# Reordering the RG-LRU mixer (convolution during input projection, memory cross-attention earlier, new scratch layout) and the kernel's start-up order

A Trainium2 kernel in raw Bass for eight cores, reviewed for correctness before it was run.

## The reference

~~~python
import jax, jax.numpy as jnp
from jax import lax
import numpy as np
D_MODEL = 1024
BATCH = 8
SEQ = 4096
DEPTH = 2
N_MEM = 256
HEAD_DIM = 64
MIX_HEADS = 12
MIX_WIDTH = MIX_HEADS * HEAD_DIM
MEM_HEADS = 4
MEM_WIDTH = MEM_HEADS * HEAD_DIM
CAT_WIDTH = MIX_WIDTH + MEM_WIDTH
D_FF = 2816
CONV_WIDTH = 4
LRU_C = 8.0
BLOCK_Q = 128
NORM_EPS = 1e-6
F32 = jnp.float32
kernel_name = "hybrid_rglru_fox_macaron_memxattn"
def rmsnorm(x, g):
    xf = x.astype(F32)
    y = xf * lax.rsqrt(jnp.mean(xf * xf, axis=-1, keepdims=True) + NORM_EPS)
    return (y * g.astype(F32)).astype(x.dtype)
def swiglu(x, w_in, w_out):
    gate, up = jnp.split(x @ w_in, 2, axis=-1)
    return (jax.nn.silu(gate) * up) @ w_out
def memory_keys_values(mem, norm_g, w_kv, k_norm_g):
    B, N, _ = mem.shape
    k, v = jnp.split(rmsnorm(mem, norm_g) @ w_kv, 2, axis=-1)
    k = rmsnorm(k.reshape(B, N, MEM_HEADS, HEAD_DIM), k_norm_g)
    v = v.reshape(B, N, MEM_HEADS, HEAD_DIM)
    return k, v
def memory_cross_attention(q, mk, mv):
    B, S = q.shape[:2]
    s = jnp.einsum('bshd,bnhd->bhsn', q, mk, preferred_element_type=F32) * (HEAD_DIM ** -0.5)
    p = jax.nn.softmax(s, axis=-1)
    o = jnp.einsum('bhsn,bnhd->bshd', p.astype(mv.dtype), mv)
    return o.reshape(B, S, MEM_WIDTH)
def causal_depthwise_conv(u, w, b):
    S = u.shape[1]
    up = jnp.pad(u, ((0, 0), (CONV_WIDTH - 1, 0), (0, 0)))
    y = b
    for tap in range(CONV_WIDTH):
        y = y + up[:, tap:tap + S] * w[tap]
    return y
def _linear_recurrence_combine(c1, c2):
    a1, b1 = c1
    a2, b2 = c2
    return a1 * a2, a2 * b1 + b2
def rg_lru(xc, w_rg, b_rg, w_ig, b_ig, lam):
    B, S, W = xc.shape
    xh = xc.reshape(B, S, MIX_HEADS, HEAD_DIM)
    r = jax.nn.sigmoid(jnp.einsum('bshi,hij->bshj', xh, w_rg).reshape(B, S, W) + b_rg).astype(F32)
    gi = jax.nn.sigmoid(jnp.einsum('bshi,hij->bshj', xh, w_ig).reshape(B, S, W) + b_ig).astype(F32)
    log_a = -LRU_C * r * jax.nn.softplus(-lam.astype(F32))
    a = jnp.exp(log_a)
    bx = jnp.sqrt(-jnp.expm1(2.0 * log_a)) * (gi * xc.astype(F32))
    _, hs = lax.associative_scan(_linear_recurrence_combine, (a, bx), axis=1)
    return hs.astype(xc.dtype)
def forgetting_attention(q, k, v, f_logit, b_f, q_g, k_g):
    B, S, _ = q.shape
    q = rmsnorm(q.reshape(B, S, MIX_HEADS, HEAD_DIM), q_g).transpose(0, 2, 1, 3)
    k = rmsnorm(k.reshape(B, S, MIX_HEADS, HEAD_DIM), k_g).transpose(0, 2, 1, 3)
    v = v.reshape(B, S, MIX_HEADS, HEAD_DIM).transpose(0, 2, 1, 3)
    log_f = jax.nn.log_sigmoid(f_logit.astype(F32) + b_f.astype(F32))
    cum = jnp.cumsum(log_f, axis=1).transpose(0, 2, 1)
    nb = S // BLOCK_Q
    q_blocks = q.reshape(B, MIX_HEADS, nb, BLOCK_Q, HEAD_DIM).transpose(2, 0, 1, 3, 4)
    c_blocks = cum.reshape(B, MIX_HEADS, nb, BLOCK_Q).transpose(2, 0, 1, 3)
    key_pos = jnp.arange(S)
    scale = HEAD_DIM ** -0.5
    def one_block(args):
        qb, cb, bi = args
        s = jnp.einsum('bhqd,bhkd->bhqk', qb, k, preferred_element_type=F32) * scale
        s = s + cb[..., None] - cum[:, :, None, :]
        q_pos = bi * BLOCK_Q + jnp.arange(BLOCK_Q)
        s = jnp.where(key_pos[None, :] <= q_pos[:, None], s, -jnp.inf)
        p = jax.nn.softmax(s, axis=-1)
        return jnp.einsum('bhqk,bhkd->bhqd', p.astype(v.dtype), v)
    o = lax.map(one_block, (q_blocks, c_blocks, jnp.arange(nb)))
    return o.transpose(1, 0, 3, 2, 4).reshape(B, S, MIX_WIDTH)
def setup_inputs(seed: int = 0) -> dict:
    key = jax.random.key(seed)
    ks = iter(jax.random.split(key, 40))
    n_lru = (DEPTH + 1) // 2
    n_fox = DEPTH // 2
    def nrm(shape, fan_in):
        return jax.random.normal(next(ks), shape, F32) * (fan_in ** -0.5)
    def gain(shape):
        return 1.0 + 0.1 * jax.random.normal(next(ks), shape, F32)
    def small(shape, s=0.1):
        return s * jax.random.normal(next(ks), shape, F32)
    x = jax.random.normal(next(ks), (BATCH, SEQ, D_MODEL), F32)
    mem = jax.random.normal(next(ks), (BATCH, N_MEM, D_MODEL), F32)
    u = jax.random.uniform(next(ks), (n_lru, MIX_WIDTH), F32, minval=0.9, maxval=0.999)
    a0 = u ** (1.0 / LRU_C)
    lru_lambda = jnp.log(a0) - jnp.log1p(-a0)
    return {
        "x": x,
        "mem": mem,
        "mem_norm_g": gain((D_MODEL,)),
        "mem_w_kv": nrm((D_MODEL, 2 * MEM_WIDTH), D_MODEL),
        "mem_k_norm_g": gain((HEAD_DIM,)),
        "ffn1_norm_g": gain((DEPTH, D_MODEL)),
        "ffn1_w_in": nrm((DEPTH, D_MODEL, 2 * D_FF), D_MODEL),
        "ffn1_w_out": nrm((DEPTH, D_FF, D_MODEL), D_FF),
        "mix_norm_g": gain((DEPTH, D_MODEL)),
        "mix_w_out": nrm((DEPTH, CAT_WIDTH, D_MODEL), CAT_WIDTH),
        "memq_norm_g": gain((DEPTH, HEAD_DIM)),
        "ffn2_norm_g": gain((DEPTH, D_MODEL)),
        "ffn2_w_in": nrm((DEPTH, D_MODEL, 2 * D_FF), D_MODEL),
        "ffn2_w_out": nrm((DEPTH, D_FF, D_MODEL), D_FF),
        "lru_w_in": nrm((n_lru, D_MODEL, 2 * MIX_WIDTH + MEM_WIDTH), D_MODEL),
        "lru_conv_w": nrm((n_lru, CONV_WIDTH, MIX_WIDTH), CONV_WIDTH),
        "lru_conv_b": small((n_lru, MIX_WIDTH), 0.01),
        "lru_w_rg": nrm((n_lru, MIX_HEADS, HEAD_DIM, HEAD_DIM), HEAD_DIM),
        "lru_b_rg": small((n_lru, MIX_WIDTH)),
        "lru_w_ig": nrm((n_lru, MIX_HEADS, HEAD_DIM, HEAD_DIM), HEAD_DIM),
        "lru_b_ig": small((n_lru, MIX_WIDTH)),
        "lru_lambda": lru_lambda,
        "fox_w_in": nrm((n_fox, D_MODEL, 3 * MIX_WIDTH + MIX_HEADS + MEM_WIDTH), D_MODEL),
        "fox_b_f": jax.random.uniform(next(ks), (n_fox, MIX_HEADS), F32, minval=1.0, maxval=6.0),
        "fox_q_norm_g": gain((n_fox, HEAD_DIM)),
        "fox_k_norm_g": gain((n_fox, HEAD_DIM)),
    }
def reference(x, mem, mem_norm_g, mem_w_kv, mem_k_norm_g,
              ffn1_norm_g, ffn1_w_in, ffn1_w_out,
              mix_norm_g, mix_w_out, memq_norm_g,
              ffn2_norm_g, ffn2_w_in, ffn2_w_out,
              lru_w_in, lru_conv_w, lru_conv_b, lru_w_rg, lru_b_rg, lru_w_ig, lru_b_ig, lru_lambda,
              fox_w_in, fox_b_f, fox_q_norm_g, fox_k_norm_g):
    B, S, _ = x.shape
    mem_k, mem_v = memory_keys_values(mem, mem_norm_g, mem_w_kv, mem_k_norm_g)
    h = x
    for i in range(DEPTH):
        j = i // 2
        h = h + 0.5 * swiglu(rmsnorm(h, ffn1_norm_g[i]), ffn1_w_in[i], ffn1_w_out[i])
        hn = rmsnorm(h, mix_norm_g[i])
        if i % 2 == 0:
            x_br, g_br, q_mem = jnp.split(hn @ lru_w_in[j], [MIX_WIDTH, 2 * MIX_WIDTH], axis=-1)
            xc = causal_depthwise_conv(x_br, lru_conv_w[j], lru_conv_b[j])
            tok = rg_lru(xc, lru_w_rg[j], lru_b_rg[j], lru_w_ig[j], lru_b_ig[j], lru_lambda[j])
            tok = tok * jax.nn.gelu(g_br)
        else:
            q, k, v, f_logit, q_mem = jnp.split(
                hn @ fox_w_in[j],
                [MIX_WIDTH, 2 * MIX_WIDTH, 3 * MIX_WIDTH, 3 * MIX_WIDTH + MIX_HEADS], axis=-1)
            tok = forgetting_attention(q, k, v, f_logit, fox_b_f[j], fox_q_norm_g[j], fox_k_norm_g[j])
        q_mem = rmsnorm(q_mem.reshape(B, S, MEM_HEADS, HEAD_DIM), memq_norm_g[i])
        cross = memory_cross_attention(q_mem, mem_k, mem_v)
        h = h + jnp.concatenate([tok, cross], axis=-1) @ mix_w_out[i]
        h = h + 0.5 * swiglu(rmsnorm(h, ffn2_norm_g[i]), ffn2_w_in[i], ffn2_w_out[i])
    return h
~~~

## The kernel before

This version passed the check below.

Parts that the change does not touch are left out, as marked.

~~~python
import contextlib
import itertools
import numpy as np
import concourse.bass as bass
import concourse.mybir as mybir
from concourse.bass_utils import run_bass_kernel_spmd
F32 = mybir.dt.float32
BF16 = mybir.dt.bfloat16
AF = mybir.ActivationFunctionType
ALU = mybir.AluOpType
D = 1024
S = 4096
DFF = 2816
NMEM = 256
HD = 64
MIXW = 768
KC = D // 128
FC = DFF // 128
EPS = 1e-6
S_TILES = S // 512
TT = 512
HALF = 0.5
# ... lines 23 to 43 left out
LAT = 0.12
class FW:
    def __init__(self, nc, stack, n_dma_sems):
# ... lines 47 to 50 left out
        for name, is_pe in (("pe", True), ("act", False), ("dve", False), ("pool", False), ("sp", False)):
            sem = stack.enter_context(nc.semaphore(f"prog_{name}"))
            self.q[name] = Q(name, sem, is_pe)
        for name, n in n_dma_sems.items():
            q = self.q[name]
            for i in range(n):
                q.dma_sems.append(stack.enter_context(nc.semaphore(f"dma_{name}_{i}")))
                q.dma_vals.append(0)
                q.dma_toks.append(None)
    def _tokens(self, reads, writes):
# ... lines 61 to 66 left out
        for b in writes:
# ... lines 68 to 70 left out
            for o in b.al:
                if o.lw is not None:
                    yield o.lw
                yield from o.rd.values()
    def ready(self, reads, writes):
        t = 0.0
        for tok in self._tokens(reads, writes):
# ... lines 78 to 80 left out
    def _deps(self, q, reads, writes, extra=()):
# ... lines 82 to 96 left out
        return t
    def op(self, qname, fn, reads=(), writes=(), signal=True, cost=0.3):
        q = self.q[qname]
        t = self._deps(q, reads, writes)
# ... lines 101 to 110 left out
        for b in reads:
            b.rd[q.name] = tok
    def dma(self, qname, out_ap, in_ap, reads=(), writes=(), nbytes=0):
        q = self.q[qname]
        i = q.dma_next
# ... lines 116 to 131 left out
    def finish(self):
        for name in ("sp", "act", "pool"):
            q = self.q[name]
            for sem, val in zip(q.dma_sems, q.dma_vals):
                if val > 0 and q.waited.get(id(sem), 0) < val:
                    q.prog.append(("wait", sem, val))
    def replay(self, qname, eng):
# ... lines 139 to 160 left out
WT_ELEMS = 2048
# ... lines 162 to 185 left out
def pack_weights(inp):
    sp = weight_specs()
    out = np.zeros((len(sp), 128, WT_ELEMS), np.float32)
    for i, (key, src, L, c0, ncols, k0, nk) in enumerate(sp):
# ... lines 190 to 197 left out
        W = inp[src]
        if L is not None:
            W = W[L]
# ... lines 201 to 241 left out
NEG = -240000.0
CB = {"ones": 0, "blk": 128, "ident": 256, "tri": 384, "sel": 512, "_n": 524}
# ... lines 244 to 256 left out
class Prog:
# ... lines 258 to 284 left out
    def sb(self, name, shape, dtype):
        return self.stack.enter_context(self.nc.sbuf_tensor("sb_" + name, shape, dtype))
    def bufs(self, name, n, shape, dtype):
        return [Buf(self.sb(f"{name}{i}", shape, dtype), f"{name}{i}") for i in range(n)]
    def _arena(self, plans):
# ... lines 290 to 299 left out
        for name, b, lo, hi in placed:
            b.al = tuple(o for _, o, l2, h2 in placed if o is not b and l2 < hi and lo < h2)
        return {name: b for name, b, _, _ in placed}
    def _alloc(self):
        nc = self.nc
        sb = self.sb
        B = Buf
        self.ident = B(sb("ident", [128, 128], F32))
        self.constb = B(sb("constb", [128, CB["_n"]], BF16))
        self.ones12 = B(sb("ones12", [128, 128], F32))
        self.vecs = B(sb("vecs", [128, self.vc["_n"]], F32))
        self.cL = B(sb("cL", [128, 24], F32))
        self.misc = B(sb("misc", [128, 8], F32))
        self.h = []
# ... lines 314 to 318 left out
        self.rstd = self.bufs("rstd", 3, [128, TT], F32)
        self.xnF = []
        for i in range(2):
            xn = sb(f"xnF{i}_", [128, 8, TT], BF16)
            self.xnF.append([B(xn[:, k, :], f"xnF{i}_{k}") for k in range(8)])
        act = sb("act", [128, FC, TT], BF16)
        self.act = [B(act[:, k, :], f"act{k}") for k in range(FC)]
        cat = sb("cat", [128, 8, TT], BF16)
        self.cat = [B(cat[:, k, :], f"cat{k}") for k in range(8)]
        self.wF = Ring(self.bufs("wF", 5, [128, WT_ELEMS], BF16))
        self.wM = Ring(self.bufs("wM", 3, [128, WT_ELEMS], BF16))
        self.fth = Ring(self.bufs("fth", 3, [128, TT], F32))
        self.fsq = Ring(self.bufs("fsq", 2, [128, TT], BF16))
        self.msq = Ring(self.bufs("msq", 3, [128, TT], BF16))
        self.mrs = Ring(self.bufs("mrs", 2, [128, TT], F32))
        self.mkT = B(sb("mkT", [128, 2, NMEM], BF16), "mkT")
        self.mv = B(sb("mv", [128, 4, 192], BF16), "mv")
        self.hstate = self.bufs("hstate", 6, [128, 1], F32)
        self.tail = self.bufs("tail", 6, [128, 4], F32)
        self.cumT = B(sb("cumT", [128, 2], F32), "cumT")
        self.bias = B(sb("bias", [128, S // 128, 12], F32), "bias")
        qmn = sb("qmn", [128, 2, TT], BF16)
        self.qmn = [B(qmn[:, c, :], f"qmn{c}") for c in range(2)]
        self.pr = Ring(self.bufs("p", 6, [128, TT], BF16))
        xn = [(f"xnM{k}", [128, TT], BF16, 1024) for k in range(8)]
        lru = xn + [(f"xbr{c}", [128, TT + 4], F32, 4 * (TT + 4)) for c in range(6)]
        lru += [(f"lt{i}", [128, TT], F32, 2048) for i in range(13)]
        lru += [(f"xcb{i}", [128, TT], BF16, 1024) for i in range(3)]
        lru += [(f"gu{i}", [128, TT], F32, 2048) for i in range(3)]
        fox = [(f"osc{i}", [128, TT], F32, 2048) for i in range(2)]
        fox += [(f"cq{i}", [128, TT], F32, 2048) for i in range(2)]
        fox += [(f"kst{i}", [128, 1024], BF16, 2048) for i in range(3)]
        fox += [(f"vst{i}", [128, 8, 192], BF16, 3072) for i in range(3)]
        fox += [("vtok", [128, 6, 4, 192], BF16, 9216)]
        fox += [(f"qT{c}", [128, TT], BF16, 1024) for c in range(6)]
        fox += [(f"kT{c}", [128, TT], BF16, 1024) for c in range(6)]
        fox += [(f"eq{i}", [128, TT], F32, 2048) for i in range(2)]
        fox += [(f"tm{i}", [128, TT], F32, 2048) for i in range(3)]
        fox += [("cum", [128, TT], F32, 2048), ("chl", [128, TT], BF16, 1024)]
        a = self._arena([lru, fox])
        self.a = a
        self.xnM = [a[f"xnM{k}"] for k in range(8)]
        ring = lambda nm, n: Ring([a[f"{nm}{i}"] for i in range(n)])
        self.lt = ring("lt", 13)
        self.xcb = ring("xcb", 3)
        self.gu = ring("gu", 3)
        self.kst = ring("kst", 3)
        self.vst = ring("vst", 3)
        self.tm = ring("tm", 3)
        ps = [Buf(self.stack.enter_context(nc.psum_tensor(f"ps{i}", [128, 512], F32)), f"ps{i}") for i in range(8)]
        self.pF = Ring(ps[0:3])
        self.pS = Ring(ps[3:6])
        self.pO = Ring(ps[6:8])
    def vcol(self, key, off=0, p1=128):
        c = self.vc[key] + off
        return self.vecs.ap[0:p1, c:c + 1]
    def cb(self, nm, w=128):
        return self.constb.ap[:, CB[nm]:CB[nm] + w]
    def wtile(self, key, ring):
        fw = self.fw
        _, src, L, c0, ncols, k0, nk = self.wspec[key]
        n = nk * ncols
        idx = self.widx[key]
        wb = ring.next()
        if key in self.wconv:
            self.write_back(ring, 0)
            db = self.wconv[key]
            fw.dma("sp", wb.ap[:, 0:n], db.ap, (db,), (wb,), 256 * n)
        else:
            fw.dma("pool", wb.ap[:, 0:n], self.wts_d[idx, :, 0:n], (), (wb,), 512 * n)
            if key[0] != "kv":
                db = Buf(self.wbf_d[idx, :, 0:n], "wd")
                self.wconv[key] = db
                ring.pend.append((db, wb, n))
            self.write_back(ring, 2)
        return wb, wb.ap[:, 0:n].rearrange("p (k n) -> p k n", k=nk)
    def write_back(self, ring, keep):
        while len(ring.pend) > keep:
            db, wb, n = ring.pend.pop(0)
            self.fw.dma("sp", db.ap, wb.ap[:, 0:n], (wb,), (db,), 256 * n)
    def mm(self, ps, out_ap, lhsT, rhs, start, stop, rd, signal=None, cost=None):
        if cost is None:
            n = 1
            for d in out_ap.shape[1:]:
                n *= d
            cost = n / 2400.0 + 0.003
        self.fw.op("pe", lambda e: e.matmul(out_ap, lhsT, rhs, start=start, stop=stop), rd, [ps],
                   stop if signal is None else signal, cost)
    SETS = {"Tanh": ("A",), "Exp": ("A", "B"), "Ln": ("B",), "Sqrt": ("C",)}
    def actf(self, name, func, out_b, in_b, out_ap=None, in_ap=None, more=(), **kw):
        o = out_b.ap if out_ap is None else out_ap
        i = in_b.ap if in_ap is None else in_ap
        fw = self.fw
        sets = self.SETS.get(name, ())
        cost = 0.1 + i.shape[-1] / 1200.0 + 0.093 * sum(isinstance(v, bass.AP) for v in kw.values())
        if sets and fw.act_set not in sets:
            fw.act_set = sets[0]
            cost += 1.3
        fw.op("act", lambda e: e.activation(o, i, func, **kw), (in_b, *more), [out_b], cost=cost)
    def act_(self, func, *a, **kw):
        self.actf({AF.Exp: "Exp", AF.Tanh: "Tanh", AF.Ln: "Ln", AF.Sqrt: "Sqrt"}.get(func, ""), func, *a, **kw)
    def tt(self, eng, out_b, a_b, b_b, op, out_ap=None, a_ap=None, b_ap=None):
        o = out_b.ap if out_ap is None else out_ap
        a = a_b.ap if a_ap is None else a_ap
        b = b_b.ap if b_ap is None else b_ap
        n = o.shape[-1]
        self.fw.op(eng, lambda e: e.tensor_tensor(o, a, b, op), (a_b, b_b), [out_b],
                   cost=(n + 100) / 960.0 if eng == "dve" else 0.3 + n / 460.0)
    def ts(self, eng, out_b, in_b, s1, s2, op0, op1, out_ap=None, in_ap=None, more=()):
        o = out_b.ap if out_ap is None else out_ap
        i = in_b.ap if in_ap is None else in_ap
        if op1 is None:
            fn = lambda e: e.tensor_scalar(o, i, s1, None, op0)
        else:
            fn = lambda e: e.tensor_scalar(o, i, s1, s2, op0, op1)
        self.fw.op(eng, fn, (in_b, *more), [out_b], cost=(o.shape[-1] + 100) / 960.0)
    def stt(self, out_b, in0_b, scalar, in1_b, op0, op1, out_ap=None, in0_ap=None, in1_ap=None, more=()):
        o = out_b.ap if out_ap is None else out_ap
        a = in0_b.ap if in0_ap is None else in0_ap
        b = in1_b.ap if in1_ap is None else in1_ap
        self.fw.op("dve", lambda e: e.scalar_tensor_tensor(o, a, scalar, b, op0, op1), (in0_b, in1_b, *more),
                   [out_b], cost=(o.shape[-1] + 100) / 960.0)
    def copy(self, eng, out_b, in_b, out_ap=None, in_ap=None):
        o = out_b.ap if out_ap is None else out_ap
        i = in_b.ap if in_ap is None else in_ap
        if eng == "act":
            fn = lambda e: e.copy(o, i)
        else:
            fn = lambda e: e.tensor_copy(o, i)
        n = o.shape[-1]
        cost = {"act": 0.1 + n / 1200.0, "dve": (n + 100) / 960.0, "pool": 0.3 + n / 900.0}[eng]
        self.fw.op(eng, fn, [in_b], [out_b], cost=cost)
    def rstd_from(self, ps, out_b, width, n=TT):
        self.act_(AF.Ln, out_b, ps, out_ap=out_b.ap[:, 0:n], in_ap=ps.ap[:, 0:n], bias=self.misc.ap[:, 0:1],
                  scale=1.0 / width, more=(self.misc,))
        self.act_(AF.Exp, out_b, out_b, out_ap=out_b.ap[:, 0:n], in_ap=out_b.ap[:, 0:n], scale=-0.5)
    def ssq(self, src, sqring, ps, k, n=TT):
        sq = sqring.next()
        self.act_(AF.Square, sq, src, out_ap=sq.ap[:, 0:n], in_ap=src.ap[:, 0:n])
        def add():
            yield need((sq,), (ps,) if k == 0 else ())
            self.mm(ps, ps.ap[:, 0:n], self.cb("ones"), sq.ap[:, 0:n], k == 0, k == 7, (sq, self.constb), True)
        return add()
    def norm_apply(self, src, gkey, rstd, dst, n=TT):
        for k in range(8):
            yield need((src[k], rstd), (dst[k],), "dve")
            self.stt(dst[k], src[k], self.vcol(gkey, k), rstd, ALU.mult, ALU.mult, out_ap=dst[k].ap[:, 0:n],
                     in0_ap=src[k].ap[:, 0:n], in1_ap=rstd.ap[:, 0:n], more=(self.vecs,))
    def headnorms(self, items, n=TT):
        sqs = []
        for ps, *_ in items:
            sq = self.msq.next()
            self.act_(AF.Square, sq, ps, out_ap=sq.ap[:, 0:n], in_ap=ps.ap[:, 0:n])
            sqs.append(sq)
        pns = []
        for sq in sqs:
            pn = self.pO.next()
            yield need((sq,), (pn,))
            self.mm(pn, pn.ap[:, 0:n], self.cb("blk"), sq.ap[:, 0:n], True, True, (sq, self.constb))
            pns.append(pn)
        rs = []
        for pn in pns:
            r = self.mrs.next()
            self.act_(AF.Ln, r, pn, out_ap=r.ap[:, 0:n], in_ap=pn.ap[:, 0:n], bias=self.misc.ap[:, 0:1],
                      scale=1.0 / HD, more=(self.misc,))
            rs.append(r)
        for r in rs:
            self.act_(AF.Exp, r, r, out_ap=r.ap[:, 0:n], in_ap=r.ap[:, 0:n], scale=-0.5)
        for (ps, gkey, out_b, out_ap), r in zip(items, rs):
            self.stt(out_b, ps, self.vcol(gkey), r, ALU.mult, ALU.mult, out_ap=out_ap, in0_ap=ps.ap[:, 0:n],
                     in1_ap=r.ap[:, 0:n], more=(self.vecs,))
    def load_x(self, t):
        i = t % 3
        self.fw.dma("sp", self.ht[i][:], self.x_d[:, :, t * TT:(t + 1) * TT].rearrange("k p s -> p k s"),
                    (), self.h[i], 4 * 128 * 8 * TT)
    def pre(self, task, dst):
        _, t, L, nm, mode = task
        h = self.h[t % 3]
# ... lines 497 to 578 left out
    def ffn_pair(self, tasks, nxt, then=None):
# ... lines 580 to 584 left out
        for half in range(2):
# ... lines 586 to 615 left out
            for oc in range(8):
                wb, w = self.wtile((nm + "o", L, oc, half), self.wF)
                for i in range(2):
# ... lines 619 to 630 left out
                    elif half == 1:
                        late.append(self.ssq(hs[i][oc], self.fsq, pss[i], oc))
                        if len(late) > 1:
                            yield from late.pop(0)
                if half == 0:
                    continue
                if prep is None:
# ... lines 638 to 647 left out
        def end():
# ... lines 649 to 653 left out
            for task in tasks:
                self.done.add(task[0])
        self.left = end()
        return prep is not None
    def stream_f(self):
        n = S_TILES
        kinds = {"A": (0, "f1", "first"), "C1": (0, "f2", "mid"), "C2": (1, "f1", "mid"), "E": (1, "f2", "last")}
        jobs = [("A", 0, 1), ("A", 2), ("C1", 0, 1), ("C2", 0, 1), ("C1", 2), ("C2", 2), ("E", 0, 1), ("A", 3), ("A", 4),
                ("C1", 3), ("E", 2), ("C2", 3)]
        for u in range(4, n):
            jobs.append(("C1", u))
            if u + 1 < n:
                jobs.append(("A", u + 1))
            jobs.append(("C2", u))
            if u + 1 < n - 1:
                jobs.append(("E", u - 1))
        jobs += [("E", n - 3), ("E", n - 2), ("E", n - 1)]
        before = {"C1": "B", "C2": "C1", "E": "D"}
        loads = {("A", 0, 1): 2, ("A", 3): 4}
        loads.update({("C1", u): u + 1 for u in range(4, n - 1)})
        self.left = None
        ready = False
        side = 0
        def pre(job, side):
            for i, t in enumerate(job[1:]):
                yield from self.pre(((job[0], t), t) + kinds[job[0]], self.xnF[side + i])
        for j, job in enumerate(jobs):
            kind = job[0]
            tasks = [((kind, t), t) + kinds[kind] for t in job[1:]]
            if not ready:
                if self.left is not None:
                    left, self.left = self.left, None
                    yield from left
                if kind in before:
                    for t in job[1:]:
                        yield ("dep", (before[kind], t))
                if job == ("A", 3):
                    self.load_x(3)
                side = 0
                yield from pre(job, side)
            side2 = 0 if len(job) == 3 or j + 1 < len(jobs) and len(jobs[j + 1]) == 3 else 1 - side
            def nxt():
                if j + 1 == len(jobs):
                    return ()
                job2 = jobs[j + 1]
                if job2[0] in before and any((before[job2[0]], t) not in self.done for t in job2[1:]):
                    return None
                if job2 == ("A", 3) or job2[0] == "A" and self.pS.held is not None:
                    return None
                return pre(job2, side2)
            t3 = loads.get(job)
            then = None if t3 is None else lambda: self.load_x(t3)
            if len(job) == 3:
                ready = yield from self.ffn_pair(tasks, nxt, then)
            else:
                ready = yield from self.ffn(tasks[0], self.xnF[side], nxt, then)
            side = side2
        left, self.left = self.left, None
        yield from left
    def stream_m(self):
        n = S_TILES
        yield from self.memory()
        order = [("B", 0), ("B", 1), ("B", 2), ("D", 0), ("D", 1), ("D", 2), ("B", 3), ("B", 4)]
        for t in range(3, n):
            order.append(("D", t))
            if t + 2 < n:
                order.append(("B", t + 2))
        for kind, t in order:
            yield ("dep", ("A", t) if kind == "B" else ("C2", t))
            yield from (self.lru(t) if kind == "B" else self.fox(t))
            self.done.add((kind, t))
    def proj(self, wb, w, sl, n0=0):
        ps = self.pS.next()
        yield need((wb, *self.xnM), (ps,))
        for k in range(8):
            self.mm(ps, ps.ap, w[:, k, sl], self.xnM[k].ap, k == 0, k == 7, (wb, self.xnM[k]))
        return ps
    def memory(self):
        fw = self.fw
        hm = self.h[2]
        for k in range(8):
            fw.dma("sp", hm[k].ap[:, 0:NMEM], self.mem_d[k], (), (hm[k],), 4 * 128 * NMEM)
        ps = self.pO.next()
        for k in range(8):
# ... lines 738 to 741 left out
        xn = self.xnM
        wkb, wk = self.wtile(("kv", 0), self.wM)
        wvb, wv = self.wtile(("kv", 1), self.wM)
        items = []
        for c in range(2):
            ps = self.pS.next()
            yield need((wkb, *xn), (ps,))
            for k in range(8):
                self.mm(ps, ps.ap[:, 0:NMEM], wk[:, k, c * 128:(c + 1) * 128], xn[k].ap[:, 0:NMEM], k == 0, k == 7,
                        (wkb, xn[k]))
            items.append((ps, "mem_k_norm_g", self.mkT, self.mkT.ap[:, c, :]))
        yield from self.headnorms(items, NMEM)
        fw.op("dve", lambda e: e.memset(self.mv.ap, 1.0), writes=[self.mv])
        for nch in range(2):
            ps = self.pS.next()
            yield need((wvb,), (ps,))
            for k in range(8):
                self.mm(ps, ps.ap[:, 0:256], xn[k].ap[:, nch * 128:(nch + 1) * 128], wv[:, k, :], k == 0, k == 7,
                        (wvb, xn[k]))
            for h2 in range(2):
# ... lines 762 to 771 left out
    LAP = 2
    def pairs(self, steps, banks):
        pend = []
        n = len(steps)
        for j in range(n + self.LAP):
            if j < n:
                pend.append((yield from steps[j][0]()))
            if j >= self.LAP:
                i = j - self.LAP
                yield need(pend[i], banks if i == 0 else ())
                steps[i][1](pend[i], i == 0, i == n - 1)
    def cross(self, L):
        for c in range(2):
            banks = (self.pO.next(), self.pO.next())
            steps = []
            for nch in range(2):
                def scores(nch=nch, c=c):
                    ss = (self.pS.next(), self.pS.next())
                    yield need((self.qmn[c],), ss)
                    for h2 in range(2):
                        b = slice(64 * h2, 64 * h2 + 64)
                        self.mm(ss[h2], ss[h2].ap, self.mkT.ap[b, c, nch * 128:(nch + 1) * 128],
                                self.qmn[c].ap[b, :], True, True, (self.mkT, self.qmn[c]),
                                cost=0.21 if h2 == 0 else 0.02)
                    out = []
                    for h2 in range(2):
                        p = self.pr.next()
                        self.act_(AF.Exp, p, ss[h2], scale=0.125)
                        out.append(p)
                    return out
                def values(p, first, last, nch=nch, c=c, banks=banks):
                    for h2 in range(2):
                        self.mm(banks[h2], banks[h2].ap, self.mv.ap[:, 2 * nch + c, 64 * h2:64 * h2 + 128],
                                p[h2].ap, first, last, (self.mv, p[h2]), True)
                steps.append((scores, values))
            yield from self.pairs(steps, banks)
            self.finalize(6 + c, *banks)
    def out_proj(self, t, L):
# ... lines 810 to 812 left out
        for g in range(4):
            wb, w = self.wtile(("mo", L, g), self.wM)
            for fc in range(2):
                oc = 2 * g + fc
                ps = self.pS.next()
                yield need((wb, *self.cat), (ps,))
                for k in range(8):
                    self.mm(ps, ps.ap, w[:, k, fc * 128:(fc + 1) * 128], self.cat[k].ap, k == 0, k == 7,
                            (wb, self.cat[k]))
                if late is not None:
                    yield from late
                self.tt("dve", h[oc], ps, h[oc], ALU.add)
                late = self.ssq(h[oc], self.msq, pss, oc)
        yield from late
        self.rstd_from(pss, self.rstd[t % 3], D)
    def lru(self, t):
        fw = self.fw
        a = self.a
        yield from self.norm_apply(self.h[t % 3], ("mix_norm_g", 0), self.rstd[t % 3], self.xnM)
        xbr = [a[f"xbr{c}"] for c in range(6)]
        sl = (slice(0, 128), slice(128, 256))
        for c in range(6):
            self.copy("pool", xbr[c], self.tail[c], out_ap=xbr[c].ap[:, 0:3], in_ap=self.tail[c].ap[:, 0:3])
        for g in range(3):
            wb, w = self.wtile(("mi", 0, g), self.wM)
            for fc in range(2):
                ps = yield from self.proj(wb, w, sl[fc])
                c = 2 * g + fc
                self.copy("act", xbr[c], ps, out_ap=xbr[c].ap[:, 3:TT + 3])
                self.copy("pool", self.tail[c], xbr[c], out_ap=self.tail[c].ap[:, 0:3], in_ap=xbr[c].ap[:, TT:TT + 3])
        def gelu(g):
            wb, w = self.wtile(("mi", 0, g), self.wM)
            for fc in range(2):
                c = 2 * g + fc - 6
                ps = yield from self.proj(wb, w, sl[fc])
                u = self.gu.next()
                self.act_(AF.Square, u, ps)
                self.ts("dve", u, u, 0.044715, 1.0, ALU.mult, ALU.add)
                self.tt("dve", u, u, ps, ALU.mult)
                self.act_(AF.Tanh, u, u, scale=0.7978845608028654)
                self.stt(self.cat[c], u, 1.0, ps, ALU.add, ALU.mult)
        def conv(c):
            acc = self.lt.next()
            yield need((xbr[c],), (acc,), "dve")
            self.ts("dve", acc, xbr[c], self.vcol("conv_w", c), self.vcol("conv_b", c), ALU.mult, ALU.add,
                    in_ap=xbr[c].ap[:, 0:TT], more=(self.vecs,))
            for tap in range(1, 4):
                yield need((), (), "dve")
                self.stt(acc, xbr[c], self.vcol("conv_w", tap * 6 + c), acc, ALU.mult, ALU.add,
                         in0_ap=xbr[c].ap[:, tap:tap + TT], more=(self.vecs,))
            return acc
        g_next = 3
        for half in range(2):
            gb, gw = self.wtile(("gates",), self.wM)
            cs = range(3 * half, 3 * half + 3)
            acc, tr, ti, m = {}, {}, {}, {}
            for c in cs:
                acc[c] = yield from conv(c)
                x = self.xcb.next()
                self.copy("pool", x, acc[c])
                if g_next < 6 and c % 3 != 2:
                    yield from gelu(g_next)
                    g_next += 1
                for j, (d, key) in enumerate(((tr, 0), (ti, 6))):
                    d[c] = self.lt.next()
                    ps = self.pS.next()
                    yield need((gb, x), (ps,))
                    self.mm(ps, ps.ap, gw[:, 2 * c + j, :], x.ap, True, True, (gb, x))
                    self.act_(AF.Tanh, d[c], ps, scale=0.5, bias=self.cL.ap[:, 12 + key + c:13 + key + c],
                              more=(self.cL,))
                m[c] = self.lt.next()
                self.act_(AF.Exp, m[c], tr[c], scale=self.cL.ap[:, 6 + c:7 + c], bias=self.cL.ap[:, 6 + c:7 + c],
                          more=(self.cL,))
                self.act_(AF.Exp, tr[c], tr[c], scale=self.cL.ap[:, c:c + 1], bias=self.cL.ap[:, c:c + 1],
                          more=(self.cL,))
                self.stt(ti[c], ti[c], 1.0, acc[c], ALU.add, ALU.mult)
            for c in cs:
                self.act_(AF.Sqrt, m[c], m[c], scale=-0.0625, bias=self.misc.ap[:, 1:2], more=(self.misc,))
            for c in cs:
                yield need((ti[c], m[c]), (), "dve")
                self.tt("dve", ti[c], ti[c], m[c], ALU.mult)
                hst = self.hstate[c]
                fw.op("dve", lambda e, o=acc[c], x0=tr[c], x1=ti[c], hst=hst: e.tensor_tensor_scan(
                    o.ap, x0.ap, x1.ap, hst.ap, ALU.mult, ALU.add), (tr[c], ti[c], hst), [acc[c]], cost=1.1)
                self.copy("pool", hst, acc[c], in_ap=acc[c].ap[:, TT - 1:TT])
                yield need((acc[c],), (), "dve")
                self.tt("dve", self.cat[c], acc[c], self.cat[c], ALU.mult)
            if half == 0:
                while g_next < 6:
                    yield from gelu(g_next)
                    g_next += 1
        wb, w = self.wtile(("mi", 0, 6), self.wM)
        items = []
        for c in range(2):
            ps = yield from self.proj(wb, w, sl[c])
            items.append((ps, ("memq_norm_g", 0), self.qmn[c], self.qmn[c].ap))
        yield from self.headnorms(items)
        yield from self.cross(0)
        yield from self.out_proj(t, 0)
    def forget(self, t):
        fw = self.fw
        a = self.a
        cum, cr, cmid, chl = a["cum"], self.tm.next(), self.msq.next(), a["chl"]
        p = slice(0, 12)
        if t > 0:
            dg = self.mrs.next()
            self.ts("dve", dg, self.ident, self.cumT.ap[p, 0:1], None, ALU.mult, None, out_ap=dg.ap[p, 0:12],
                    in_ap=self.ident.ap[p, 0:12], more=(self.cumT,))
            pb = self.pO.next()
            yield need((dg,), (pb,))
            self.mm(pb, pb.ap[:, 0:12], self.ones12.ap[p, 0:128], dg.ap[p, 0:12], True, True, (dg, self.ones12))
            o = self.bias.ap[:, 0:4 * t, :]
            b = pb.ap[:, 0:12].unsqueeze(1).broadcast_to([128, 4 * t, 12])
            fw.op("dve", lambda e: e.tensor_tensor(o, o, b, ALU.add), (self.bias, pb), [self.bias],
                  cost=0.15 + t * 0.05)
        wb, w = self.wtile(("mf",), self.wM)
        ps = self.pS.next()
        yield need((wb, *self.xnM), (ps,))
        for k in range(8):
            self.mm(ps, ps.ap[p, :], w[:, k, 0:12], self.xnM[k].ap, k == 0, k == 7, (wb, self.xnM[k]))
        lf = self.mrs.next()
        self.act_(AF.Exp, lf, ps, out_ap=lf.ap[p, :], in_ap=ps.ap[p, :], scale=-1.0, bias=self.misc.ap[p, 2:3],
                  more=(self.misc,))
        self.act_(AF.Ln, lf, lf, out_ap=lf.ap[p, :], in_ap=lf.ap[p, :], bias=self.ones12.ap[p, 0:1],
                  more=(self.ones12,))
        fw.op("dve", lambda e: e.tensor_tensor_scan(cum.ap[p, :], self.ones12.ap[p, 0:1].broadcast_to([12, TT]), lf.ap[p, :], 0.0, ALU.mult,
                                                     ALU.subtract), (lf, self.ones12), [cum], cost=1.1)
        self.copy("pool", self.cumT, cum, out_ap=self.cumT.ap[p, 0:1], in_ap=cum.ap[p, TT - 1:TT])
        fw.op("dve", lambda e: e.memset(chl.ap[0:96, :], 0.0), writes=[chl], cost=0.6)
        self.copy("dve", chl, cum, out_ap=chl.ap[0:12, :], in_ap=cum.ap[p, :])
        self.tt("dve", cr, cum, chl, ALU.subtract, out_ap=cr.ap[p, :], a_ap=cum.ap[p, :], b_ap=chl.ap[0:12, :])
        self.copy("dve", cmid, cr, out_ap=cmid.ap[p, :], in_ap=cr.ap[p, :])
        self.copy("act", chl, cmid, out_ap=chl.ap[32:44, :], in_ap=cmid.ap[p, :])
        self.tt("dve", chl, cr, cmid, ALU.subtract, out_ap=chl.ap[64:76, :], a_ap=cr.ap[p, :], b_ap=cmid.ap[p, :])
        for tc in range(4):
            tp = self.pS.next()
            yield need((cum,), (tp,))
            fw.op("pe", lambda e, tp=tp, tc=tc: e.transpose(tp.ap[:, 0:12], cum.ap[p, tc * 128:(tc + 1) * 128],
                                                           self.ident.ap[p, 0:12]),
                  (cum, self.ident), [tp], cost=0.1)
            self.ts("dve", self.bias, tp, -1.0, None, ALU.mult, None, out_ap=self.bias.ap[:, 4 * t + tc, :],
                    in_ap=tp.ap[:, 0:12])
    def fox(self, t):
# ... lines 956 to 1087 left out
        for c in range(6):
            if t > 0:
# ... lines 1090 to 1092 left out
                for h2 in range(2):
                    self.tt("dve", osc[h2], banks[h2], a[f"eq{h2}"], ALU.mult)
            banks = (self.pO.next(), self.pO.next())
            yield from self.pairs(diag_steps(c, banks), banks)
            if c + 1 < 6:
                yield from prep(c + 1)
            if t > 0:
                for h2 in range(2):
                    self.tt("dve", osc[h2], banks[h2], osc[h2], ALU.add)
                self.finalize(c, *osc)
            else:
                self.finalize(c, *banks)
        yield from self.out_proj(t, 1)
    def _consts(self):
        fw = self.fw
        fw.dma("act", self.vecs.ap, self.vecs_d, (), (self.vecs,), 70000)
        fw.dma("pool", self.constb.ap, self.constb_d, (), (self.constb,), 260000)
        fw.dma("act", self.ident.ap, self.ident_d, (), (self.ident,), 65536)
        v = self.vc
        m = self.misc
        fw.op("dve", lambda e: e.memset(m.ap[:, 0:1], EPS), writes=[m])
        fw.op("dve", lambda e: e.memset(m.ap[:, 1:2], 0.0625), writes=[m])
        fw.op("dve", lambda e: e.memset(self.ones12.ap, 1.0), writes=[self.ones12])
        self.ts("dve", m, self.vecs, -1.0, None, ALU.mult, None, out_ap=m.ap[:, 2:3], in_ap=self.vcol("b_f"))
        t = self.mrs.next()
        self.act_(AF.Exp, t, self.vecs, out_ap=t.ap[:, 0:6], in_ap=self.vecs.ap[:, v["lam"]:v["lam"] + 6], scale=-1.0)
        self.act_(AF.Ln, t, t, out_ap=t.ap[:, 0:6], in_ap=t.ap[:, 0:6], bias=self.ones12.ap[:, 0:1],
                  more=(self.ones12,))
        for i, s in ((0, -4.0), (6, -8.0)):
            self.ts("dve", self.cL, t, s, None, ALU.mult, None, out_ap=self.cL.ap[:, i:i + 6], in_ap=t.ap[:, 0:6])
        for i, nm in ((12, "b_rg"), (18, "b_ig")):
            self.ts("dve", self.cL, self.vecs, HALF, None, ALU.mult, None, out_ap=self.cL.ap[:, i:i + 6],
                    in_ap=self.vecs.ap[:, v[nm]:v[nm] + 6])
        for c in range(6):
            for b in (self.hstate[c], self.tail[c]):
                fw.op("dve", lambda e, b=b: e.memset(b.ap, 0.0), writes=[b], cost=0.1)
    def _run(self):
        fw = self.fw
        self.done = set()
        self.load_x(0)
        self.load_x(1)
        streams = [self.stream_m(), self.stream_f()]
        wait = [None, None]
        live = [True, True]
        def advance(i):
            wait[i] = next(streams[i], None)
            live[i] = wait[i] is not None
        def when(i):
            if not live[i]:
                return None
            if wait[i][0] == "dep":
                if wait[i][1] not in self.done:
                    return None
                advance(i)
                return when(i)
            eng, rd, wr = wait[i]
            return max(fw.ready(rd, wr), 0.0 if eng == "pe" else fw.q[eng].t)
        advance(0)
        advance(1)
        while live[0] or live[1]:
            now = fw.q["pe"].t + 0.05
            m, f = when(0), when(1)
            if m is None and f is None:
                assert not live[0] and not live[1]
                break
            if m is None:
# ... lines 1159 to 1163 left out
    def _emit(self):
        nc = self.nc
        fw = self.fw
        with nc.Block() as block:
# ... lines 1168 to 1171 left out
            def _(e):
                fw.replay("act", e)
            @block.vector
            def _(e):
# ... lines 1176 to 1183 left out
_CACHE = {}
# ... lines 1185 to 1205 left out
~~~

## The change

The change shortens the RG-LRU layer's critical path. Each depthwise convolution runs while the next input projection is on the PE, and the memory cross-attention moves ahead of the gates so that the PE has work while VectorE convolves. The recurrence gate `tr` now lives in the spent `xbr` buffers, so the scratch ring drops from 13 to 12 slots, and `xcb` becomes six fixed buffers. At start-up the first x tile is loaded in eight pieces, and both first FFN norms are emitted before the memory branch begins.

~~~diff
--- before.py
+++ after.py
@@ -341,10 +341,10 @@
         self.qmn = [B(qmn[:, c, :], f"qmn{c}") for c in range(2)]
         self.pr = Ring(self.bufs("p", 6, [128, TT], BF16))
         xn = [(f"xnM{k}", [128, TT], BF16, 1024) for k in range(8)]
         lru = xn + [(f"xbr{c}", [128, TT + 4], F32, 4 * (TT + 4)) for c in range(6)]
-        lru += [(f"lt{i}", [128, TT], F32, 2048) for i in range(13)]
-        lru += [(f"xcb{i}", [128, TT], BF16, 1024) for i in range(3)]
+        lru += [(f"lt{i}", [128, TT], F32, 2048) for i in range(12)]
+        lru += [(f"xcb{i}", [128, TT], BF16, 1024) for i in range(6)]
         lru += [(f"gu{i}", [128, TT], F32, 2048) for i in range(3)]
         fox = [(f"osc{i}", [128, TT], F32, 2048) for i in range(2)]
         fox += [(f"cq{i}", [128, TT], F32, 2048) for i in range(2)]
         fox += [(f"kst{i}", [128, 1024], BF16, 2048) for i in range(3)]
@@ -358,10 +358,10 @@
         a = self._arena([lru, fox])
         self.a = a
         self.xnM = [a[f"xnM{k}"] for k in range(8)]
         ring = lambda nm, n: Ring([a[f"{nm}{i}"] for i in range(n)])
-        self.lt = ring("lt", 13)
-        self.xcb = ring("xcb", 3)
+        self.lt = ring("lt", 12)
+        self.xcb = [a[f"xcb{c}"] for c in range(6)]
         self.gu = ring("gu", 3)
         self.kst = ring("kst", 3)
         self.vst = ring("vst", 3)
         self.tm = ring("tm", 3)
@@ -436,9 +436,9 @@
         o = out_b.ap if out_ap is None else out_ap
         a = in0_b.ap if in0_ap is None else in0_ap
         b = in1_b.ap if in1_ap is None else in1_ap
         self.fw.op("dve", lambda e: e.scalar_tensor_tensor(o, a, scalar, b, op0, op1), (in0_b, in1_b, *more),
-                   [out_b], cost=(o.shape[-1] + 100) / 960.0)
+                   [out_b], cost=(o.shape[-1] + (100 if isinstance(scalar, float) else 180)) / 960.0)
     def copy(self, eng, out_b, in_b, out_ap=None, in_ap=None):
         o = out_b.ap if out_ap is None else out_ap
         i = in_b.ap if in_ap is None else in_ap
         if eng == "act":
@@ -676,8 +676,13 @@
         side = 0
         def pre(job, side):
             for i, t in enumerate(job[1:]):
                 yield from self.pre(((job[0], t), t) + kinds[job[0]], self.xnF[side + i])
+        yield from self.pre((("A", 0), 0) + kinds["A"], self.xnF[0])
+        self.load_x(1)
+        yield from self.pre((("A", 1), 1) + kinds["A"], self.xnF[1])
+        self.done.add("begun")
+        ready = True
         for j, job in enumerate(jobs):
             kind = job[0]
             tasks = [((kind, t), t) + kinds[kind] for t in job[1:]]
             if not ready:
@@ -711,8 +716,9 @@
         left, self.left = self.left, None
         yield from left
     def stream_m(self):
         n = S_TILES
+        yield ("dep", "begun")
         yield from self.memory()
         order = [("B", 0), ("B", 1), ("B", 2), ("D", 0), ("D", 1), ("D", 2), ("B", 3), ("B", 4)]
         for t in range(3, n):
             order.append(("D", t))
@@ -830,17 +836,38 @@
         a = self.a
         yield from self.norm_apply(self.h[t % 3], ("mix_norm_g", 0), self.rstd[t % 3], self.xnM)
         xbr = [a[f"xbr{c}"] for c in range(6)]
         sl = (slice(0, 128), slice(128, 256))
+        acc, xcb = {}, {}
         for c in range(6):
             self.copy("pool", xbr[c], self.tail[c], out_ap=xbr[c].ap[:, 0:3], in_ap=self.tail[c].ap[:, 0:3])
+        def conv(c):
+            acc[c] = self.lt.next()
+            self.ts("dve", acc[c], xbr[c], self.vcol("conv_w", c), self.vcol("conv_b", c), ALU.mult, ALU.add,
+                    in_ap=xbr[c].ap[:, 0:TT], more=(self.vecs,))
+            for tap in range(1, 4):
+                yield need((), (), "dve")
+                self.stt(acc[c], xbr[c], self.vcol("conv_w", tap * 6 + c), acc[c], ALU.mult, ALU.add,
+                         in0_ap=xbr[c].ap[:, tap:tap + TT], more=(self.vecs,))
+            xcb[c] = self.xcb[c]
+            self.copy("act", xcb[c], acc[c])
         for g in range(3):
             wb, w = self.wtile(("mi", 0, g), self.wM)
             for fc in range(2):
                 ps = yield from self.proj(wb, w, sl[fc])
                 c = 2 * g + fc
                 self.copy("act", xbr[c], ps, out_ap=xbr[c].ap[:, 3:TT + 3])
                 self.copy("pool", self.tail[c], xbr[c], out_ap=self.tail[c].ap[:, 0:3], in_ap=xbr[c].ap[:, TT:TT + 3])
+                if c > 0:
+                    yield from conv(c - 1)
+        wb, w = self.wtile(("mi", 0, 6), self.wM)
+        items = []
+        for c in range(2):
+            ps = yield from self.proj(wb, w, sl[c])
+            items.append((ps, ("memq_norm_g", 0), self.qmn[c], self.qmn[c].ap))
+        yield from self.headnorms(items)
+        yield from conv(5)
+        yield from self.cross(0)
         def gelu(g):
             wb, w = self.wtile(("mi", 0, g), self.wM)
             for fc in range(2):
                 c = 2 * g + fc - 6
@@ -850,65 +877,39 @@
                 self.ts("dve", u, u, 0.044715, 1.0, ALU.mult, ALU.add)
                 self.tt("dve", u, u, ps, ALU.mult)
                 self.act_(AF.Tanh, u, u, scale=0.7978845608028654)
                 self.stt(self.cat[c], u, 1.0, ps, ALU.add, ALU.mult)
-        def conv(c):
-            acc = self.lt.next()
-            yield need((xbr[c],), (acc,), "dve")
-            self.ts("dve", acc, xbr[c], self.vcol("conv_w", c), self.vcol("conv_b", c), ALU.mult, ALU.add,
-                    in_ap=xbr[c].ap[:, 0:TT], more=(self.vecs,))
-            for tap in range(1, 4):
-                yield need((), (), "dve")
-                self.stt(acc, xbr[c], self.vcol("conv_w", tap * 6 + c), acc, ALU.mult, ALU.add,
-                         in0_ap=xbr[c].ap[:, tap:tap + TT], more=(self.vecs,))
-            return acc
-        g_next = 3
+        tr, ti, m = {}, {}, {}
+        tr_ap = [xbr[c].ap[:, 0:TT] for c in range(6)]
         for half in range(2):
+            cs = range(3 * half, 3 * half + 3)
             gb, gw = self.wtile(("gates",), self.wM)
-            cs = range(3 * half, 3 * half + 3)
-            acc, tr, ti, m = {}, {}, {}, {}
             for c in cs:
-                acc[c] = yield from conv(c)
-                x = self.xcb.next()
-                self.copy("pool", x, acc[c])
-                if g_next < 6 and c % 3 != 2:
-                    yield from gelu(g_next)
-                    g_next += 1
-                for j, (d, key) in enumerate(((tr, 0), (ti, 6))):
-                    d[c] = self.lt.next()
+                tr[c], ti[c], m[c] = xbr[c], self.lt.next(), self.lt.next()
+                for j, d, o, key in ((0, tr[c], tr_ap[c], 0), (1, ti[c], ti[c].ap, 6)):
                     ps = self.pS.next()
-                    yield need((gb, x), (ps,))
-                    self.mm(ps, ps.ap, gw[:, 2 * c + j, :], x.ap, True, True, (gb, x))
-                    self.act_(AF.Tanh, d[c], ps, scale=0.5, bias=self.cL.ap[:, 12 + key + c:13 + key + c],
+                    yield need((gb, xcb[c]), (ps,))
+                    self.mm(ps, ps.ap, gw[:, 2 * c + j, :], xcb[c].ap, True, True, (gb, xcb[c]))
+                    self.act_(AF.Tanh, d, ps, out_ap=o, scale=0.5, bias=self.cL.ap[:, 12 + key + c:13 + key + c],
                               more=(self.cL,))
-                m[c] = self.lt.next()
-                self.act_(AF.Exp, m[c], tr[c], scale=self.cL.ap[:, 6 + c:7 + c], bias=self.cL.ap[:, 6 + c:7 + c],
-                          more=(self.cL,))
-                self.act_(AF.Exp, tr[c], tr[c], scale=self.cL.ap[:, c:c + 1], bias=self.cL.ap[:, c:c + 1],
-                          more=(self.cL,))
+                self.act_(AF.Exp, m[c], tr[c], in_ap=tr_ap[c], scale=self.cL.ap[:, 6 + c:7 + c],
+                          bias=self.cL.ap[:, 6 + c:7 + c], more=(self.cL,))
+                self.act_(AF.Exp, tr[c], tr[c], out_ap=tr_ap[c], in_ap=tr_ap[c], scale=self.cL.ap[:, c:c + 1],
+                          bias=self.cL.ap[:, c:c + 1], more=(self.cL,))
                 self.stt(ti[c], ti[c], 1.0, acc[c], ALU.add, ALU.mult)
+            for g in ((3, 4), (5,))[half]:
+                yield from gelu(g)
             for c in cs:
                 self.act_(AF.Sqrt, m[c], m[c], scale=-0.0625, bias=self.misc.ap[:, 1:2], more=(self.misc,))
             for c in cs:
                 yield need((ti[c], m[c]), (), "dve")
                 self.tt("dve", ti[c], ti[c], m[c], ALU.mult)
                 hst = self.hstate[c]
-                fw.op("dve", lambda e, o=acc[c], x0=tr[c], x1=ti[c], hst=hst: e.tensor_tensor_scan(
-                    o.ap, x0.ap, x1.ap, hst.ap, ALU.mult, ALU.add), (tr[c], ti[c], hst), [acc[c]], cost=1.1)
+                fw.op("dve", lambda e, o=acc[c], x0=tr_ap[c], x1=ti[c], hst=hst: e.tensor_tensor_scan(
+                    o.ap, x0, x1.ap, hst.ap, ALU.mult, ALU.add), (tr[c], ti[c], hst), [acc[c]], cost=1.25)
                 self.copy("pool", hst, acc[c], in_ap=acc[c].ap[:, TT - 1:TT])
                 yield need((acc[c],), (), "dve")
                 self.tt("dve", self.cat[c], acc[c], self.cat[c], ALU.mult)
-            if half == 0:
-                while g_next < 6:
-                    yield from gelu(g_next)
-                    g_next += 1
-        wb, w = self.wtile(("mi", 0, 6), self.wM)
-        items = []
-        for c in range(2):
-            ps = yield from self.proj(wb, w, sl[c])
-            items.append((ps, ("memq_norm_g", 0), self.qmn[c], self.qmn[c].ap))
-        yield from self.headnorms(items)
-        yield from self.cross(0)
         yield from self.out_proj(t, 0)
     def forget(self, t):
         fw = self.fw
         a = self.a
@@ -1128,10 +1129,10 @@
                 fw.op("dve", lambda e, b=b: e.memset(b.ap, 0.0), writes=[b], cost=0.1)
     def _run(self):
         fw = self.fw
         self.done = set()
-        self.load_x(0)
-        self.load_x(1)
+        for k in range(8):
+            fw.dma("sp", self.h[0][k].ap, self.x_d[k, :, 0:TT], (), (self.h[0][k],), 4 * 128 * TT)
         streams = [self.stream_m(), self.stream_f()]
         wait = [None, None]
         live = [True, True]
         def advance(i):
~~~

## The check

The check is the build for the chip, then a run in the instruction-level simulator with its race detector on. The run must end, and the outputs must be finite and agree with the reference within bounds. The ways it can end:

A. it passes
B. a data race: two accesses to the same memory (SBUF, PSUM or DRAM) that nothing orders, a PSUM bank conflict among them
C. a semaphore race: a wait that different increments can meet, or an increment or clear that is not ordered with a wait and can change what the wait sees
D. deadlock or hang: instructions wait on each other for ever, whether the build finds the cycle, the simulator stops, or the run times out
E. NaN or inf turns up in an output or on the way
F. wrong values: finite, but they differ from the reference by more than the check allows
G. a read of memory that was never written or still holds another tile's data, or an access out of bounds
H. the build refuses the kernel: no space, an operand or instruction that the hardware rules do not allow, or a check of the builder such as low-precision accumulation
I. the chip stops the program with an error

## The review, before the run

**Ordering model.** Engine order comes from tokens on each `Buf`, aliases included (`for o in b.al`). Two names for one slot therefore produce waits, not a race. The framework does not know liveness: if `Ring.next()` hands out a slot whose value is still needed, the overwrite is synchronised and the value is lost. Ring counts are the main risk.

**The `lt` ring.** `Ring` itself is not shown; it is taken as cyclic.
- Before, each half allocated acc, tr, ti and m for three channels. That is 12 live values in 13 slots, all dead before the next half.
- Now `conv(c)` does `acc[c] = self.lt.next()` for all six channels first, so acc0..acc5 take slots s..s+5.
- Half 0 runs `tr[c], ti[c], m[c] = xbr[c], self.lt.next(), self.lt.next()` for c = 0..2 and takes s+6..s+11. All 12 slots are then in use.
- Half 1 takes six more, which wrap to s..s+5:
  - ti3 = acc0, m3 = acc1, ti4 = acc2: these accumulators are dead.
  - m4 = acc3, ti5 = acc4, m5 = acc5: these are still needed.

Half 1 in emission order:
- c=3 and c=4: `self.stt(ti[c], ti[c], 1.0, acc[c], ALU.add, ALU.mult)` still sees the right acc3 and acc4.
- c=5: `self.act_(AF.Exp, m[c], tr[c], ...)` writes m5 over acc5. The `stt` that follows reads acc5 and gets a² in place of the convolved input.
- Scan loop, c=3: the scan writes `acc[3]`, which is m4. At c=4, `self.tt("dve", ti[c], ti[c], m[c], ALU.mult)` then multiplies by channel 3's hidden state.
- c=4: the scan writes `acc[4]`, which is ti5. At c=5 the input term is channel 4's hidden state.

Chunks 4 and 5 (heads 8 to 11) are therefore wrong in every tile. A lru call takes 18 slots, 18 mod 12 = 6, so only s moves; the relative collision is the same on every trip. Nothing else visible in `lru` draws from `lt`: `gelu` uses `gu`, `headnorms` uses `msq` and `mrs`, and `cross` uses `pr`.

**Size and kind of the damage.** The `Sqrt` calls for m3..m5 come before the scans, so their arguments stay non-negative. The scans have a below 1, so the states stay bounded and finite. A factor near 0.25·sqrt(1−a²) is replaced by a hidden state several times larger. This affects 256 of the 1024 columns entering `mix_w_out`, and the bad states carry across tiles in `hstate`. The output error should be far beyond bf16 noise.

**Checked and found safe.**
- `tr` in `xbr[c].ap[:, 0:TT]`: the conv taps (DVE) and the tail copy (Pool) read `xbr[c]` earlier, and the Tanh write waits for both. The next trip's tail copy waits for the scan's read.
- Tail columns: data fills 3..514 and the tail takes 512..514. Column 515 is never read.
- Arena: lru becomes 57536 bytes and fox is 58368, so no extra space is needed. Overlaps are recomputed in `al`.
- `xcb`: six fixed buffers, each written once by ACT per tile and read by two gate matmuls.
- `cat`: `cross` fills chunks 6 and 7 and `gelu` fills 0..5 before each half's final multiply.
- PSUM: the two q_mem banks are still held only across `headnorms`, as before.
- Start-up: `done.add("begun")` precedes the first FFN pair, so stream_m's dep is met. `ready = True` skips only the norms already emitted. `load_x(1)` precedes the second norm.
- The `cost` edits affect scheduling estimates, and through them only how the two streams interleave.

**Lesser doubt.** `memory()` borrows `h[2]` and now starts later, while `load_x(2)` is emitted inside the first FFN pair by `then`. If `then` came before memory's norm reads, the keys would be computed from x. The pair is long compared with memory's norm, so this is probably fine. It would also show up as wrong values.

**Least trusted place:** the half-1 `self.lt.next()` allocations against the live acc3..acc5.

Chances: A 3%, B 1%, C 0.5%, D 1%, E 1%, F 92%, G 0.5%, H 0.8%, I 0.2%.

Forecast: F

## The result

The version gave wrong values.

~~~text
output 0 (8, 4096, 1024): relative error 2.218e+00 (under 2e-2 is asked for); farthest at (4, 3335, 712): 89.69963073730469 for -1.5148954391479492
~~~

## The repair

A later version passed the same check. Against the failing version:

~~~diff
--- before.py
+++ after.py
@@ -353,19 +353,19 @@
         fox += [(f"qT{c}", [128, TT], BF16, 1024) for c in range(6)]
         fox += [(f"kT{c}", [128, TT], BF16, 1024) for c in range(6)]
         fox += [(f"eq{i}", [128, TT], F32, 2048) for i in range(2)]
         fox += [(f"tm{i}", [128, TT], F32, 2048) for i in range(3)]
         fox += [("cum", [128, TT], F32, 2048), ("chl", [128, TT], BF16, 1024)]
         a = self._arena([lru, fox])
         self.a = a
         self.xnM = [a[f"xnM{k}"] for k in range(8)]
         ring = lambda nm, n: Ring([a[f"{nm}{i}"] for i in range(n)])
-        self.lt = ring("lt", 12)
+        self.lt = [a[f"lt{i}"] for i in range(12)]
         self.xcb = [a[f"xcb{c}"] for c in range(6)]
         self.gu = ring("gu", 3)
         self.kst = ring("kst", 3)
         self.vst = ring("vst", 3)
         self.tm = ring("tm", 3)
         ps = [Buf(self.stack.enter_context(nc.psum_tensor(f"ps{i}", [128, 512], F32)), f"ps{i}") for i in range(8)]
         self.pF = Ring(ps[0:3])
         self.pS = Ring(ps[3:6])
         self.pO = Ring(ps[6:8])
@@ -835,19 +835,19 @@
         fw = self.fw
         a = self.a
         yield from self.norm_apply(self.h[t % 3], ("mix_norm_g", 0), self.rstd[t % 3], self.xnM)
         xbr = [a[f"xbr{c}"] for c in range(6)]
         sl = (slice(0, 128), slice(128, 256))
         acc, xcb = {}, {}
         for c in range(6):
             self.copy("pool", xbr[c], self.tail[c], out_ap=xbr[c].ap[:, 0:3], in_ap=self.tail[c].ap[:, 0:3])
         def conv(c):
-            acc[c] = self.lt.next()
+            acc[c] = self.lt[c]
             self.ts("dve", acc[c], xbr[c], self.vcol("conv_w", c), self.vcol("conv_b", c), ALU.mult, ALU.add,
                     in_ap=xbr[c].ap[:, 0:TT], more=(self.vecs,))
             for tap in range(1, 4):
                 yield need((), (), "dve")
                 self.stt(acc[c], xbr[c], self.vcol("conv_w", tap * 6 + c), acc[c], ALU.mult, ALU.add,
                          in0_ap=xbr[c].ap[:, tap:tap + TT], more=(self.vecs,))
             xcb[c] = self.xcb[c]
             self.copy("act", xcb[c], acc[c])
         for g in range(3):
@@ -878,19 +878,19 @@
                 self.tt("dve", u, u, ps, ALU.mult)
                 self.act_(AF.Tanh, u, u, scale=0.7978845608028654)
                 self.stt(self.cat[c], u, 1.0, ps, ALU.add, ALU.mult)
         tr, ti, m = {}, {}, {}
         tr_ap = [xbr[c].ap[:, 0:TT] for c in range(6)]
         for half in range(2):
             cs = range(3 * half, 3 * half + 3)
             gb, gw = self.wtile(("gates",), self.wM)
             for c in cs:
-                tr[c], ti[c], m[c] = xbr[c], self.lt.next(), self.lt.next()
+                tr[c], ti[c], m[c] = xbr[c], self.lt[6 + c % 3], self.lt[9 + c % 3]
                 for j, d, o, key in ((0, tr[c], tr_ap[c], 0), (1, ti[c], ti[c].ap, 6)):
                     ps = self.pS.next()
                     yield need((gb, xcb[c]), (ps,))
                     self.mm(ps, ps.ap, gw[:, 2 * c + j, :], xcb[c].ap, True, True, (gb, xcb[c]))
                     self.act_(AF.Tanh, d, ps, out_ap=o, scale=0.5, bias=self.cL.ap[:, 12 + key + c:13 + key + c],
                               more=(self.cL,))
                 self.act_(AF.Exp, m[c], tr[c], in_ap=tr_ap[c], scale=self.cL.ap[:, 6 + c:7 + c],
                           bias=self.cL.ap[:, 6 + c:7 + c], more=(self.cL,))
                 self.act_(AF.Exp, tr[c], tr[c], out_ap=tr_ap[c], in_ap=tr_ap[c], scale=self.cL.ap[:, c:c + 1],
~~~

## Why

**The fault.** The convolutions now take all six accumulators from the scratch ring before any gate work. The ring was shrunk in the same change to `self.lt = ring("lt", 12)`. One call of `lru` takes 18 slots: six through `acc[c] = self.lt.next()`, then two per channel through `tr[c], ti[c], m[c] = xbr[c], self.lt.next(), self.lt.next()`. `Ring` is not printed; the count below takes it as cyclic.

Call the starting slot s.
- acc0..acc5 hold s..s+5.
- Half 0 takes s+6..s+11 for ti and m of channels 0 to 2, which fills the ring.
- Half 1 wraps: ti3, m3 and ti4 land on acc0, acc1 and acc2, which half 0 has finished with.
- m4, ti5 and m5 land on acc3, acc4 and acc5, which are still wanted: acc5 has yet to be read by its `stt`, and all three are the outputs of the half-1 scans.

**What the half-1 instructions then do.**
1. At c=5 the `Exp` into `m[c]` overwrites acc5. The `stt` after it multiplies by a² and not by the convolved input.
2. The scan for c=3 writes `acc[3]`, which is m4. Channel 3 itself is right.
3. At c=4, `self.tt("dve", ti[c], ti[c], m[c], ALU.mult)` multiplies by channel 3's hidden state in place of 0.25·sqrt(1−a²).
4. The scan for c=4 writes `acc[4]`, which is ti5. At c=5 the scan input becomes channel 4's state times m5. This also hides step 1, since the bad ti5 is overwritten before the scan loop reads it.

Chunks 4 and 5 of `cat`, columns 512 to 767, are therefore wrong in every tile, and `hstate` carries the wrong states onward. Since 18 mod 12 is 6, the next call starts at another slot but collides in the same pattern.

**Why it is reported as wrong values.** Both names refer to the same `Buf`, so the framework orders every write after the earlier reads. Nothing is unordered and nothing unwritten is read; a live value is simply replaced. The square roots run before the half-1 scans, so their inputs are sound. The result is finite and far off: relative error 2.218 where under 2e-2 is asked.

**The repair.** Three lines change, and they work together.
- `self.lt = [a[f"lt{i}"] for i in range(12)]` turns the ring into fixed slots.
- `acc[c] = self.lt[c]` gives the accumulators slots 0 to 5 for the whole call.
- `self.lt[6 + c % 3], self.lt[9 + c % 3]` gives ti slots 6 to 8 and m slots 9 to 11. Half 1 reuses half 0's ti and m, which the half-0 scan loop has already consumed; the `Buf` tokens order the new writes after those reads.

Six plus three plus three is twelve, so the space was always enough; only the order of hand-out was wrong. This is a cure, and no printed line of the repair is unrelated. Everything else in the change (`tr` kept in `xbr`, the fixed `xcb`, the earlier cross-attention, the new start-up) is untouched in the version that passed. A ring of 18 slots would also remove the collision, but its 12288 more bytes per partition in the lru plan would not fit in SBUF beside this kernel's other buffers (not run).

**Not settled.** No intermediate values are shown. The reported position lies behind the output projection and further layers, so it does not tell chunk 4's share from chunk 5's.

## On a chip

By the code, a chip would make the same overwrites and so give wrong values too, because they are properly ordered instructions and not a timing accident. No chip run is shown.

## The review in hindsight

The review named the cause and the letter. The deciding step was to count ring hand-outs per call with real numbers: "All 12 slots are then in use", followed by the list of what each half-1 slot still held. It separated dead slots (acc0 to acc2) from live ones (acc3 to acc5) by following the emission order. It also noted that token ordering cannot protect a value from being recycled, which rightly ruled out a race.

One detail is incomplete and one is loose. The a² read into ti5 happens as listed, but by the review's own next lines the scan for c=4 overwrites ti5 before the scan loop uses it, so that misread never reaches the output. And the c=5 scan input is channel 4's state times m5, not the state alone.

The lesser doubt about `h[2]` at start-up is not borne out: the repaired version leaves that order unchanged and passes.

## What to carry to other kernels

When a change moves an allocation from a ring earlier, or keeps its value longer, recount every hand-out from the first use of a buffer to its last, later writes into it included (here the scans into `acc[c]`), not just the number of values alive at once. Here twelve slots were enough for the live values, but the cyclic order gave away slots that the half-1 code had yet to use while dead ones lay free. Dependency tracking by buffer orders such an overwrite correctly and so hides it from a race detector; in this run the comparison with the reference showed it. Where lifetimes differ in length, fixed slots per role make the reuse easier to check than one shared ring; each slot's last use must still come before it is handed on.
